# A change to a kernel

A Trainium2 kernel in raw Bass. Each change is traced through the code before it is run; then its result is given, and at the end why.

## The inputs

From the reference program:

~~~python
D_MODEL = 1024
BATCH = 1
SEQ = 512
DEPTH = 1
CHUNK = 64
N_HEADS = D_MODEL // 128
HEAD_DIM = 64
ATT_W = N_HEADS * HEAD_DIM
Q_BLOCK = 128
CONV_C = D_MODEL // 2
CONV_K = 31
PEER_HEADS = 8
PEER_DK = 128
PEER_DHALF = PEER_DK // 2
N_KEYS = 128
N_EXPERTS = N_KEYS * N_KEYS
PEER_TOPK = 16
PEER_BLOCK = 128
ALPHA = (2.0 * DEPTH) ** 0.25
BETA = (8.0 * DEPTH) ** -0.25
LN_EPS = 1e-5
SPLIT_SIZES = (ATT_W, ATT_W, ATT_W, N_HEADS, CONV_C, CONV_C, D_MODEL, D_MODEL)
IN_WIDTH = int(sum(SPLIT_SIZES))
kernel_name = "hybrid_fox_conformer_peer_block"
_drawn_inputs = setup_inputs
def setup_inputs(seed: int = 0) -> dict:
    key = jax.random.key(seed)
    ks = jax.random.split(key, 24)
    f32 = jnp.float32
    nrm = lambda k, shp: jax.random.normal(k, shp, f32)
    L, D = DEPTH, D_MODEL
    return {
        "x": nrm(ks[0], (BATCH, SEQ, D)),
        "c": nrm(ks[1], (BATCH, D)),
        "w_mod": nrm(ks[2], (L, D, 6 * D)) * (0.5 * D ** -0.5),
        "b_mod": nrm(ks[3], (L, 6 * D)) * 0.02,
        "w_in": nrm(ks[4], (L, D, IN_WIDTH)) * D ** -0.5,
        "b_f": jax.random.uniform(ks[5], (L, N_HEADS), f32, 1.0, 5.0),
        "conv_w": nrm(ks[6], (L, CONV_K, CONV_C)) * CONV_K ** -0.5,
        "conv_b": nrm(ks[7], (L, CONV_C)) * 0.02,
        "conv_ln_g": 1.0 + 0.02 * nrm(ks[8], (L, CONV_C)),
        "conv_ln_b": 0.02 * nrm(ks[9], (L, CONV_C)),
        "w_attn_out": nrm(ks[10], (L, ATT_W, D)) * (ATT_W ** -0.5 * BETA),
        "w_conv_out": nrm(ks[11], (L, CONV_C, D)) * (CONV_C ** -0.5 * BETA),
        "w_out": nrm(ks[12], (L, D, D)) * (D ** -0.5 * BETA),
        "ln1_g": 1.0 + 0.02 * nrm(ks[13], (L, D)),
        "ln1_b": 0.02 * nrm(ks[14], (L, D)),
        "peer_wq": nrm(ks[15], (L, D, PEER_HEADS * PEER_DK)) * D ** -0.5,
        "peer_sub_keys": nrm(ks[16], (L, 2, N_KEYS, PEER_DHALF)) * PEER_DHALF ** -0.5,
        "peer_u": nrm(ks[17], (L, N_EXPERTS, D)) * D ** -0.5,
        "peer_v": nrm(ks[18], (L, N_EXPERTS, D)) * BETA,
        "ln2_g": 1.0 + 0.02 * nrm(ks[19], (L, D)),
        "ln2_b": 0.02 * nrm(ks[20], (L, D)),
    }
def setup_inputs(seed=0):
    import zlib
    import numpy as np
    out = dict(_drawn_inputs(seed))
    spreads = {}
    factors = {'conv_b': 3.061, 'conv_ln_g': 3.967, 'conv_ln_b': 4.261, 'ln2_g': 2.835, 'ln2_b': 2.949}
    for name, (base, spread) in spreads.items():
        noise = np.random.default_rng([zlib.crc32(name.encode()), seed]).standard_normal(out[name].shape)
        drawn = base * np.exp(spread * noise) if base else spread * noise
        out[name] = __import__('jax').numpy.asarray(drawn.astype(out[name].dtype))
    for name, factor in factors.items():
        out[name] = (out[name] * factor).astype(out[name].dtype)
    return out
~~~

## The kernel

This version passes the check below. Parts that the changes do not touch are left out, as marked.

~~~python
from contextlib import ExitStack
import concourse.bass as bass
from concourse import mybir
F32 = mybir.dt.float32
F32R = mybir.dt.float32r
I32 = mybir.dt.int32
U32 = mybir.dt.uint32
ALU = mybir.AluOpType
ACT = mybir.ActivationFunctionType
AX = mybir.AxisListType.X
P = 128
D = 1024
T = 512
KD = D // P
TT = T // P
# ... lines 16 to 22 left out
PH = 8
NK = 128
TOPK = 16
MODT = 6 * D // P
EPS = 1e-5
ALPHA = 2.0 ** 0.25
NEG = -3.0e38
HALF = D // 2
C0, V0, F0, Q0, K0, G0 = 0, 8, 12, 13, 17, 21
Y0, O0, W0, NBLK = 37, 45, 53, 61
RAW = 4
SPL = 3
STREAM = [("mod", 0), ("mod", 8), ("mod", 1), ("mod", 9), ("w", 0), ("mod", 2), ("w", 1), ("mod", 10), ("w", 2)]
for _m in range(3, 8):
    STREAM += [("mod", _m), ("mod", _m + 8)]
for _n in range(3, NBLK):
    STREAM.append(("w", _n))
    if G0 <= _n < Y0 and (_n - G0) % 2 == 0:
        STREAM.append(("mod", (_n - G0) // 2 + 16))
    elif _n >= Y0:
# ... lines 43 to 50 stand in the diff
TN = TD * P
TB = 32
NTB = TN // TB
TOK = 4
WIDE = 8
NBT = P // TOK
NG = CH // GR
SLOTS = PH * TOPK
RING = 8
QUAD = 32
ORDER = (1, 2, 3, 0)
STEPS = (16, 16, 24, 24)
S_AT = (0, 16, 32, 56)
FILL = 8
SPILL = sum(STEPS)
BESIDE = (CH - SPILL) // GR
PRE = SPILL + FILL
PS = 8
VR = 4
# ... lines 70 to 77 stand in the diff
GATE_UNIT = [KD * GATE_LEAD + b * KD * (STEPS[2] - GATE_LEAD) // NBT for b in range(NBT)]
EXP_STEP = (10, 10, 16, 16)
SCATTERS = ((1,) * 6 + (26,), (1, 4, 1, 46), (1, 0))
ZEROS = 16
W_GROUP = BESIDE - 2
V_GROUP = W_GROUP + 1
ROW_GROUP = NG - 4
assert len(DOT_F) == FILL and len(DOT_G) == GR
assert sum(DOT_F) + sum(DOT_G) * V_GROUP == SLOTS
assert [sum(n) for n in LOWS] == [STEPS[0], STEPS[2]] and sum(ONES) * WIDE == P
def build(nc, x, cb, b_modc, w_modt, wblk, b_fc, conv_wc, conv_vec, keys_t, u_t, u_tab, v_tab, rows, out):
    with ExitStack() as ctx:
        KB = 1024
        base = (nc.sbuf_base + 31) // 32 * 32
        def sb(name, shape, dt, kb):
            return nc.alloc_sbuf_tensor_at(name, shape, dt, offset=base + int(kb * KB))
        def sem(name):
# ... lines 95 to 110 left out
        cvn_hi = sb("cvn_hi", [P, CT, T], F32R, 104)
        cvn_lo = sb("cvn_lo", [P, CT, T], F32R, 112)
        vals = sb("vals", [P, TT, AW], F32, 120)
        sg = sb("sg", [P, 2, T], F32, 128)
        rows1 = sb("rows1", [P, 3, D], F32, 120)
        hc = sb("hc", [P, CT, T + TAPS - 1], F32, 132)
        conv = sb("conv", [P, CT, T], F32, 141)
        ga = sb("ga", [P, KD, T], F32, 149)
        gb = sb("gb", [P, KD, T], F32, 165)
        xn = sb("xn", [P, TT, D], F32, 149)
        uraw = sb("uraw", [P, KD, T], F32, 165)
        attT = sb("attT", [P, AT, T], F32, 181)
        frow = sb("frow", [HEADS, 4, T], F32, 189)
        cs = sb("cs", [P, D], F32, 197)
        rbc = sb("rbc", [P, 4, T], F32, 189)
        qT = sb("qT", [P, PH, T], F32, 72)
        gelz = sb("gelz", [P, PS, TN], F32, 88)
# ... lines 128 to 134 stand in the diff
        selW = sb("selW", [P, SLOTS], F32, 190.5)
        zeros = sb("zeros", [P, HALF], F32, 132)
        ring = sb("ring", [P, RING, D], F32, 152)
        acc = sb("acc", [P, TT, D], F32, 184)
        gring = sb("gring", [P, 2, NTB, 4, TB], F32, 72)
        wf = sb("wf", [P, 2, TN], F32, 84)
        vhi = sb("vhi", [P, VR, HALF], F32R, 104)
        vlo = sb("vlo", [P, VR, HALF], F32R, 112)
        eh = sb("eh", [P, GR, TN], F32R, 120)
        el = sb("el", [P, GR, TN], F32R, 132)
        vraw = sb("vraw", [P, VR, HALF], F32, 144)
        eye = sb("eye", [P, QUAD, QUAD], F32, 0)
        gback = sb("gback", [P, 3, 2, TN], F32, 4)
        wT = sb("wT", [P, P], F32, 13)
        wz = sb("wz", [P, P, QUAD], F32, 16)
        xfin = sb("xfin", [P, TT, D], F32, 32)
        rows2 = sb("rows2", [P, 3, D], F32, 48)
# ... lines 152 to 156 left out
        cur = [201 * KB]
        def small(name, shape, dt):
            n = 4
            for s in shape[1:]:
                n *= s
            t = nc.alloc_sbuf_tensor_at(name, shape, dt, offset=base + cur[0])
# ... lines 163 to 165 left out
        iota = small("iota", [P, NK], F32)
        consts = small("consts", [P, P], F32)
        modc = small("modc", [P, MODT], F32)
        bmod = small("bmod", [P, MODT], F32)
        convw = small("convw", [P, CT, TAPS], F32)
        convv = small("convv", [P, 3, CT], F32)
        bf = small("bf", [HEADS, 1], F32)
        stats = small("stats", [P, TT, 2, 6], F32)
        mv = small("mv", [P, TT, 2], F32)
        sq = small("sq", [P, 4, TT], F32)
        att_s = small("att_s", [P, 4, TT], F32)
        idxN = small("idxN", [P, SLOTS], I32)
        idxT = small("idxT", [P, P], I32)
        own_g = small("own_g", [P, SLOTS], F32)
        own_a = small("own_a", [P, SLOTS], F32)
        tokI = small("tokI", [P, 2], I32)
        tokF = small("tokF", [P, 3], F32)
        assert cur[0] <= nc.sbuf_usable_end - base, cur[0]
# ... lines 184 to 191 stand in the diff
        sel = sb("sel", [P, 2, PH, TOPK], F32, 109.5)
# ... lines 193 to 200 stand in the diff
        x1_dram = nc.dram_tensor("x_after_first", [TT, P, D], F32, kind="Internal").ap()
        small_in = sem("small_in")
        x_in = [sem(f"x_in{t}") for t in range(TT)]
        c_in = sem("c_in")
        raw_in = [sem(f"raw_in{i}") for i in range(RAW)]
        raw_free = sem("raw_free")
        blk_hi = sem("blk_hi")
        blk_mm = sem("blk_mm")
        dch = sem("dch")
        ach = sem("ach")
        pch = sem("pch")
        const_r = sem("const_r")
        mask_r = sem("mask_r")
        cs_r = sem("cs_r")
        var_r = sem("var_r")
        dev_r = sem("dev_r")
# ... lines 217 to 269 left out
        eq_r = sem("eq_r")
        eqm_r = sem("eqm_r")
# ... lines 272 to 280 left out
        gt_sb = sem("gt_sb")
        stage_out = [sem(f"stage_out{i}") for i in range(2)]
# ... lines 283 to 314 left out
            def link(self, ins):
                self.n += 1
                ins.then_inc(self.s, 1)
                self.eng.wait_ge(self.s, self.n)
# ... lines 319 to 342 left out
        def z_wait(pe, n):
            last = [m for m in TILES if m < n and z_bank[m] == z_bank[n]]
            if last:
                m = last[-1]
                if m in by_dve:
                    pe.wait_ge(z_dve, by_dve.index(m) + 1)
                else:
                    pe.wait_ge(z_act, by_act.index(m) + 1)
# ... lines 351 to 353 left out
        def on_pool(c):
            return any(c - c0 - 2 in steps for c0, steps in zip(S_AT, SEARCHING))
        def low_before(c):
            theirs = sum(on_pool(i) for i in range(c))
# ... lines 358 to 360 left out
        def _(sp):
            sp.dma_start(cs[:], cb.broadcast_to([P, D])).then_inc(c_in, 16)
            for s in range(RAW):
                sp.dma_start(raw[:, s, :], w_modt[STREAM[s][1]]).then_inc(raw_in[s], 16)
                sp.dma_start(xres[:, s, :], x[s * P:(s + 1) * P, :]).then_inc(x_in[s], 16)
            for dst, src in ((bmod[:], b_modc), (bf[:], b_fc), (convw[:], conv_wc), (convv[:], conv_vec)):
                sp.dma_start(dst, src).then_inc(small_in, 16)
            def stream(s):
                kind, n = STREAM[s]
                if s >= RAW:
                    sp.wait_ge(raw_free, s - RAW + 1)
                sp.dma_start(raw[:, s % RAW, :], w_modt[n] if kind == "mod" else wblk[n]).then_inc(raw_in[s % RAW], 16)
            for s in range(RAW, len(STREAM)):
                stream(s)
            sp.wait_ge(const_r, 2)
            for side in range(2):
                sp.dma_start(keys[side * DH:(side + 1) * DH, side * NK:(side + 1) * NK],
                             keys_t[side]).then_inc(small_in, 16)
            def load_u(c):
                vector, pool_own = low_before(c - RAW + 1)
                need(sp, u_lo, vector)
                need(sp, u_lo_pool, pool_own)
                if c < RAW:
                    sp.wait_ge(raw_free, len(STREAM) - (len(STREAM) - 1 - c) % RAW)
                sp.dma_start(raw[:, c % RAW, :], u_t[c]).then_inc(u_in[c % RAW], 16)
            def load_v(g, k, half):
                n, c = half * GR + k, chunk(GR * g + k)
                need(sp, v_lo, 16 * g + n - VR + 1)
                src = v_half[c, half]
                sp.dma_start(vraw[:, n % VR, :], src).then_inc(v_in[n % VR], 16)
            def store_gel(m):
                sp.wait_ge(gel_r, 4 * m + 4)
                sp.dma_start(gel_dram[m], gelz[:, m % 2 * 4:m % 2 * 4 + 4, :]).then_inc(gel_out[m % 2], 16)
            def zero(z):
# ... lines 395 to 415 stand in the diff
                need(sp, w_mul, 4 * q - 4)
                c = chunk(4 * q)
                sp.dma_start(gring[:, q % 2].rearrange("p b f t -> p (b f t)"),
                             gates_dram[:, c // 4].rearrange("p b f -> p (b f)")).then_inc(g_in[q % 2], 16)
            def load_back(pr):
                m = chunk(2 * pr) // 4
                sp.wait_ge(u_mm, CH)
                sp.wait_ge(w_mul, 2 * pr - 4)
                sp.wait_ge(gel_out[m % 2], 16 * (m // 2 + 1))
                sp.dma_start(gback[:, pr % 3], gel_dram[m, :, 2 * (pr % 2):2 * (pr % 2) + 2, :]
                             ).then_inc(back_in[pr % 3], 16)
            for i in range(2):
                sp.wait_ge(stage_out[i], 16 * (LAID * NBT // 16))
            for k in range(VR):
                load_v(0, k, 0)
            load_u(PRE)
            sp.wait_ge(gate_add, 16 * SLOTS)
# ... lines 433 to 455 left out
            for g in range(NG):
                if g == ROW_GROUP:
                    sp.wait_ge(x1_out, 16)
                    sp.dma_start(xfin[:, 0:TD, :], x1_dram[1:TT].rearrange("t p d -> p t d")).then_inc(x1_in, 16)
                    sp.dma_start(xfin[:, TD, :], x1_dram[0]).then_inc(x1_in, 16)
                    for i in range(2):
                        sp.dma_start(rows2[:, 1 + i, :], rows[2 + i:3 + i].broadcast_to([P, D])).then_inc(fin_in, 16)
# ... lines 463 to 467 left out
            for i, t in enumerate((TD, 0, 1)):
                sp.wait_ge(y_p, i + 1)
                r = (t + 1) % TT * P
                sp.dma_start(out[r:r + P, :], xfin[:, t, :]).then_inc(y_out, 16)
            for half in range(2):
                sp.wait_ge(y_r, half + 1)
                cut = slice(half * HALF, (half + 1) * HALF)
                sp.dma_start(out[TD * P:TT * P, cut], xfin[:, TD - 1, cut]).then_inc(y_out, 16)
            sp.wait_ge(y_out, 16 * (TT + 1))
        @block.gpsimd
        def _(pool):
# ... lines 479 to 482 left out
            nc.gpsimd.iota(iota[:], pattern=[[1, NK]], base=0, channel_multiplier=0,
                           allow_small_or_imprecise_dtypes=True)
            nc.gpsimd.iota(tokI[:], pattern=[[0, 2]], base=0, channel_multiplier=1)
# ... lines 486 to 501 left out
            for i in range(2):
                pool.dma_start(rows1[:, 1 + i, :], rows[i:i + 1].broadcast_to([P, D])).then_inc(row_in, 16)
# ... lines 504 to 507 left out
            def gain_bias(dst, src, rows_of, t):
                ch.link(nc.gpsimd.tensor_tensor(src[:, t, :], src[:, t, :], rows_of[:, 1, :], ALU.mult))
                return nc.gpsimd.tensor_tensor(dst[:, t, :], src[:, t, :], rows_of[:, 2, :], ALU.add)
            pool.wait_ge(row_in, 32)
            for i, t in enumerate((3, 2)):
# ... lines 513 to 517 left out
            def gather(j):
                if j == 0:
                    pool.wait_ge(sel_r, TT)
                    pool.wait_ge(gt_mm, NBT * LAID)
# ... lines 522 to 529 left out
            def scatter(n):
# ... lines 531 to 533 left out
                if n % TOPK == 0:
                    need(pool, gate_add, 16 * n)
                pool.indirect_dma_start(
                    out=gates_flat, out_offset=bass.IndirectOffsetOnAxis(ap=selS[:, n:n + 1], axis=0),
                    in_=selW[:, n:n + 1], in_offset=None, compute_op=ALU.add).then_inc(gate_add, 16)
            for i in SEARCHING[0]:
                low_u(S_AT[0] + i + 2)
            scattered = 0
            for s in range(1, TT):
                for i, count in zip(SEARCHING[s], SCATTERS[s - 1]):
                    low_u(S_AT[s] + i + 2)
# ... lines 545 to 562 left out
            for i, t in enumerate((TD, 0, 1)):
                pool.wait_ge(xa_r, 6 + i + 1)
                nc.gpsimd.tensor_tensor(xfin[:, t, :], acc[:, t, :], rows2[:, 2, :], ALU.add).then_inc(y_p, 1)
        @block.scalar
        def _(act):
# ... lines 568 to 573 left out
            def root(done, ts=slice(0, TT)):
# ... lines 575 to 585 left out
            def scaled(dst, src, t):
                return nc.scalar.activation(dst[:, t, :], src[:, t, :], ACT.Identity, scale=sq[:, 2, t:t + 1],
# ... lines 588 to 599 left out
            for n in range(G0):
                if n > 1:
                    hi(n + 2)
                if n >= Q0:
                    act.wait_ge(blk_mm, n + 1)
                    dst = qa if n < K0 else ka
                    for r in range(2):
                        ins = nc.scalar.activation(dst[0:DH, 2 * ((n - Q0) % 4) + r, :],
# ... lines 608 to 693 left out
            for half in range(2):
                root(3 + half, slice(2 * half, 2 * half + 2))
# ... lines 696 to 719 left out
                    act.wait_ge(gel_out[m % 2], 16 * (m // 2))
                nc.scalar.activation(gelz[:, c % PS, :], bank[c % 2][:, 0:TN], ACT.Gelu_apprx_tanh).then_inc(gel_r, 1)
            def ahead(c):
                if c:
                    gelu(c - 1)
                if c + 2 < CH:
                    part_u(c + 2)
            def gates(l, b):
                n = NBT * l + b
                blk, t0 = n // (TB // TOK), b % (TB // TOK) * TOK
                s = blk % 2
                if n == 0:
                    act.wait_ge(zero_out, 16 * ZEROS)
                if t0 == 0 and blk > 1:
                    act.wait_ge(stage_out[s], 16 * (blk // 2))
                act.wait_ge(gt_mm, n + 1)
# ... lines 736 to 741 stand in the diff
                    if j == EXP_STEP[s]:
                        act.wait_ge(gate_sub, s + 1)
                        nc.scalar.activation(sel[:, 1, :, :], cv[:], ACT.Exp).then_inc(gate_exp, 1)
                    if s >= TT - LAID:
                        for b in range(NBT):
                            if GATE_UNIT[b] // KD == j:
                                gates(s - TT + LAID, b)
            part_u(0)
            part_u(1)
            for s in range(TT):
                selecting(s)
            def part_w(c, k):
                act.wait_ge(w_mul, c + 1)
                nc.scalar.activation(eh[:, k, :], wf[:, k % 2, :], ACT.Copy).then_inc(w_hi, 1)
            def part_v(g, n, last=False):
                act.wait_ge(v_in[n % VR], 16 * (4 * g + n // VR + 1))
# ... lines 758 to 760 left out
                hi_slot, _ = v_slot(n, last)
                nc.scalar.activation(hi_slot, vraw[:, n % VR, :], ACT.Copy).then_inc(v_hi, 1)
            for j in range(FILL):
                ahead(SPILL + j)
                if j == 4:
                    for i in range(2):
                        act.wait_ge(stage_out[i], 16 * (LAID * NBT // 16))
# ... lines 768 to 772 left out
            def group(g, last=False):
                for k in range(GR):
# ... lines 775 to 782 left out
                    if last and k == 6:
                        root(5, slice(TD, TT))
# ... lines 785 to 800 left out
            for i, t in enumerate((TD, 0, 1, 2)):
                if i:
                    root(5 + i, slice(t, t + 1))
# ... lines 804 to 808 left out
        def _(dve):
# ... lines 810 to 829 left out
            def bn(src, t, i):
                return nc.vector.bn_stats(stats[:, t, i, :], src[:, t, i * HALF:(i + 1) * HALF])
            def scales(last, roots, between=lambda: None, shift=True, ts=slice(0, TT), meanwhile=None):
# ... lines 833 to 837 left out
                nc.vector.tensor_scalar(sq[:, 0, ts], mv[:, ts, 1], EPS, None, ALU.add).then_inc(var_r, 1)
# ... lines 839 to 845 left out
                link(nc.vector.tensor_scalar(sq[:, 3, ts], sq[:, 3, ts], -0.5, 1.5, ALU.mult, ALU.add))
# ... lines 847 to 850 left out
            def scaled(dst, src, t):
                return nc.vector.tensor_scalar(dst[:, t, :], src[:, t, :], mv[:, t, 0:1], sq[:, 2, t:t + 1],
                                               ALU.subtract, ALU.mult)
            def centred(dst, src, rows_of, t):
                return nc.vector.scalar_tensor_tensor(out=dst[:, t, :], in0=src[:, t, :], scalar=mv[:, t, 0:1],
                                                      in1=rows_of[:, 1, :], op0=ALU.subtract, op1=ALU.mult)
            def finished(dst, src, rows_of, t, cut=slice(0, D)):
                return nc.vector.scalar_tensor_tensor(out=dst[:, t, cut], in0=src[:, t, cut],
                                                      scalar=sq[:, 2, t:t + 1], in1=rows_of[:, 2, cut],
                                                      op0=ALU.mult, op1=ALU.add)
# ... lines 861 to 864 left out
            def bias(m, n, one):
                link(nc.vector.tensor_tensor(modc[:, m:m + n], modc[:, m:m + n], bmod[:, m:m + n], ALU.add))
                if one:
                    link(nc.vector.tensor_scalar(modc[:, m:m + n], modc[:, m:m + n], 1.0, None, ALU.add))
# ... lines 869 to 878 left out
            link(nc.vector.tensor_scalar(bmod[:, 8:16], bmod[:, 8:16], 1.0, None, ALU.add))
            until(2)
            for kd in range(KD + 1):
                if kd < KD:
# ... lines 883 to 886 left out
                    nc.vector.tensor_tensor(both, both, bmod[:, kd:kd + 9:8], ALU.add).then_inc(mod_r, 1)
# ... lines 888 to 891 left out
            def tap(j):
                k, i = taps[j]
                if k == 0:
                    nc.vector.tensor_scalar(conv[:, i, :], hc[:, i, 0:T], convw[:, i, 0:1], convv[:, 0, i:i + 1],
                                            ALU.mult, ALU.add).then_inc(conv_d, 1)
                else:
                    dve.wait_ge(conv_d, j - DC + 1)
                    nc.vector.scalar_tensor_tensor(out=conv[:, i, :], in0=hc[:, i, k:k + T],
                                                   scalar=convw[:, i, k:k + 1], in1=conv[:, i, :],
                                                   op0=ALU.mult, op1=ALU.add).then_inc(conv_d, 1)
            until(3)
            for n in range(G0):
                if n > 1:
                    until(n + 2)
                if n == F0:
                    dve.wait_ge(blk_mm, n + 1)
                    nc.vector.tensor_scalar(frow[:, 2, :], bank[z_bank[n]][0:HEADS, :], bf[:, 0:1], None,
                                            ALU.add).then_inc(f_log, 1)
                    dve.wait_ge(f_log, 1)
                    nc.vector.memset(frow[:, 1, :], 1.0).then_inc(z_dve, 1)
                elif n == Q0 + 1:
# ... lines 913 to 915 left out
                    link(nc.vector.tensor_tensor_scan(frow[:, 0, :], frow[:, 1, :], frow[:, 2, :], 0.0,
                                                      ALU.mult, ALU.add))
# ... lines 918 to 922 left out
                elif n < V0 and (n - C0) % 2 == 1:
                    i = (n - C0) // 2
                    dve.wait_ge(const_r, 1)
                    dve.wait_ge(z_act, by_act.index(n) + 1)
# ... lines 927 to 934 left out
            def score_max(h, q):
                dve.wait_ge(s_mm, 4 * h + q + 1)
                w = P * (q + 1)
                nc.vector.tensor_tensor_reduce(out=bank[4 + q % 2][:, 0:w], in0=bank[4 + q % 2][:, 0:w],
                                               in1=mask[:, T - w:T], scale=1.0, scalar=-NEG, op0=ALU.add,
# ... lines 940 to 971 left out
            def diagonals(dst, m0):
                for m in range(KD):
                    last = nc.vector.tensor_scalar(dst[:, m, :], ident[:], modc[:, m0 + m:m0 + m + 1], None, ALU.mult)
# ... lines 975 to 990 left out
            nc.vector.tensor_scalar(rbc[:, 0, :], bank[5][:, :], EPS, None, ALU.add).then_inc(conv_v, 1)
# ... lines 992 to 995 left out
            link(nc.vector.tensor_scalar(rbc[:, 3, :], rbc[:, 3, :], -0.5, 1.5, ALU.mult, ALU.add))
# ... lines 997 to 1009 left out
            for j in range(4):
# ... lines 1011 to 1013 left out
                for r in range(2):
                    nc.vector.tensor_tensor(ga[:, 2 * j + r, :], ga[:, 2 * j + r, :], gb[:, 2 * j + r, :],
                                            ALU.add).then_inc(m_raw, 1)
# ... lines 1017 to 1021 left out
            def gate_row(dst, banks, n):
                dve.wait_ge(g_mm, n)
                for half in range(2):
                    last = nc.vector.tensor_scalar(dst[:, half * HALF:(half + 1) * HALF], bank[banks + half][:, :],
                                                   float(CC), 1.0, ALU.mult, ALU.add)
# ... lines 1027 to 1032 left out
            def gate_bank(t, half):
                cut = slice(half * HALF, (half + 1) * HALF)
# ... lines 1035 to 1039 left out
            def plus_x(t, half):
                cut = slice(half * HALF, (half + 1) * HALF)
                return nc.vector.scalar_tensor_tensor(out=xres[:, t, cut], in0=xres[:, t, cut], scalar=ALPHA,
                                                      in1=outg[:, t, cut], op0=ALU.mult, op1=ALU.add)
# ... lines 1044 to 1075 left out
            scales(last, 3, ts=slice(0, 2))
            scaled(xn, xres, 0).then_inc(xn_r, 1)
            for i, t in enumerate((3, 2)):
# ... lines 1079 to 1081 left out
            scales(last, 4, ts=slice(2, 4))
# ... lines 1083 to 1124 left out
            both = [(h, s) for h in range(PH) for s in range(2)]
            heads = range(PH)
            def select(s):
                t = ORDER[s]
                lays = s - TT + LAID
                made = [0, 0]
                def beside(point):
                    if lays >= 0 and point == 1:
                        transposed(s - 1)
                    lows, ones = LOWS[lays >= 0][point], ONES[point] if lays >= 0 else 0
                    for i in range(max(lows, ones)):
                        if i < ones:
                            one_hots(lays, made[1])
                            made[1] += 1
                        if i < lows:
                            low_u(S_AT[s] + made[0] + 2)
                            made[0] += 1
                beside(0)
                dve.wait_ge(sc_mm, s + 1)
                best([bank[4 + h // 2][:, (h % 2) * 256 + e * NK:(h % 2) * 256 + (e + 1) * NK] for h, e in both],
                     [sv[:, h, e, :] for h, e in both], [si[:, h, e, :] for h, e in both],
                     [sc2[:, 2 * h + e, :] for h, e in both], beside, sc_read)
                link(nc.vector.tensor_copy(sif[:], si[:]))
                if s == 0:
                    first = si[:, :, 0, :].bitcast(I32)
                    parts = selI[:].rearrange("p r (h k) -> p r h k", k=TOPK)
                    nc.vector.tensor_scalar(parts[:, 0], first, 2, None, ALU.logical_shift_right)
                    link(nc.vector.tensor_scalar(parts[:, 1], first, 3, None, ALU.bitwise_and))
                    link(nc.vector.tensor_copy(sel[:], parts))
                    link(nc.vector.tensor_scalar(sel[:, 1, :, :], sel[:, 1, :, :], float(TB), None, ALU.mult))
                    nc.vector.scalar_tensor_tensor(out=sif[:, :, 0, :], in0=sel[:, 0, :, :], scalar=float(4 * TN),
                                                   in1=sel[:, 1, :, :], op0=ALU.mult, op1=ALU.add)
                    link(nc.vector.tensor_scalar(sif[:, :, 1, :], sif[:, :, 1, :], float(NK * TN), tokF[:, 2:3],
# ... lines 1158 to 1172 stand in the diff
                     [pos[:, h, :] for h in heads], [cand2[:, h, :] for h in heads], lambda point: None)
                beside(7)
                nc.vector.tensor_copy(posf[:], pos[:])
# ... lines 1176 to 1203 stand in the diff
                weights = {0: selW, TT - 1: own_g}
                numbers = {0: selS, TT - 1: idxN}
                to = weights[s][:].rearrange("p (h k) -> p h k", k=TOPK) if s in weights else sel[:, 1, :, :]
                last = nc.vector.tensor_tensor(to, sel[:, 1, :, :],
                                               gsum[:, 1, :].unsqueeze(2).broadcast_to([P, PH, TOPK]), ALU.mult)
                if s in numbers:
# ... lines 1210 to 1215 stand in the diff
                    nc.vector.tensor_copy(idxT[:], bank[2][:, 0:P]).then_inc(selT_sb, 1)
                    return
                nc.vector.tensor_copy(selT[:, 2, :], bank[2][:, P:2 * P])
                link(nc.vector.tensor_copy(selI[:, 0, :], bank[2][:, 0:P]))
                link(nc.vector.tensor_scalar(selI[:, 1, :], selI[:, 0, :], NK - 1, None, ALU.bitwise_and))
                link(nc.vector.tensor_scalar(selI[:, 0, :], selI[:, 0, :], NK.bit_length() - 1, None,
                                             ALU.logical_shift_right))
                link(nc.vector.tensor_copy(selT[:, 0:2, :], selI[:]))
                nc.vector.nop().then_inc(selT_sb, 1)
            def one_hots(l, o):
                shape = [P, WIDE, NK]
                n = P // WIDE * l + o
                if n == 0:
                    dve.wait_ge(xs_r, 2)
                need(dve, gt_mm, 2 * (n - BUFS) + 2)
                row = one[n % BUFS]
                part = slice(o * WIDE, (o + 1) * WIDE)
                keys_of = iota[:].unsqueeze(1).broadcast_to(shape)
                link(nc.vector.tensor_tensor(row[:, 1], selT[:, 0, part].unsqueeze(2).broadcast_to(shape), keys_of,
                                             ALU.is_equal))
                nc.vector.tensor_tensor(row[:, 0], selT[:, 1, part].unsqueeze(2).broadcast_to(shape), keys_of,
                                        ALU.is_equal)
                nc.vector.tensor_tensor(row[:, 1], row[:, 1], selT[:, 2, part].unsqueeze(2).broadcast_to(shape),
                                        ALU.mult).then_inc(one_r, 1)
            nc.vector.tensor_scalar(tokI[:, 1:2], tokI[:, 1:2], TB.bit_length() - 1, None, ALU.logical_shift_right)
            link(nc.vector.tensor_scalar(tokI[:, 0:1], tokI[:, 0:1], TB - 1, None, ALU.bitwise_and))
            link(nc.vector.tensor_copy(tokF[:, 0:2], tokI[:]))
            link(nc.vector.tensor_scalar(tokF[:, 2:3], tokF[:, 1:2], float(4 * TB), tokF[:, 0:1],
                                         ALU.mult, ALU.add))
# ... lines 1245 to 1248 left out
            def weigh(g, k):
                n = GR * g + k
                c, q, pr = chunk(n), n // 4, n // 2
                if g < BESIDE:
                    dve.wait_ge(gel_r, c + 1)
                    src = gelz[:, c % PS, :]
                else:
                    dve.wait_ge(back_in[pr % 3], 16 * ((pr - BESIDE * GR // 2) // 3 + 1))
                    src = gback[:, pr % 3, c % 2, :]
# ... lines 1258 to 1260 left out
                nc.vector.tensor_tensor(wf[:, k % 2, :].rearrange("p (b t) -> p b t", t=TB),
                                        src.rearrange("p (b t) -> p b t", t=TB),
# ... lines 1263 to 1277 left out
            def add(g, half, first):
                for t in range(TD):
                    wait_sum(g, half, t)
                    need(dve, pv_add, 2 * TD * g + TD * half + t - 2 * TD + 1)
                    dst = acc[:, t, half * HALF:(half + 1) * HALF]
                    src = pv_bank(g, half, t)[:, :]
                    if first:
                        nc.vector.tensor_copy(dst, src).then_inc(pv_add, 1)
                    else:
                        nc.vector.tensor_tensor(dst, dst, src, ALU.add).then_inc(pv_add, 1)
            def residual(t, half):
                cut = slice(half * HALF, (half + 1) * HALF)
                dve.wait_ge(pv_add, 2 * TD * (NG - 2))
                link(nc.vector.tensor_tensor(acc[:, t, cut], acc[:, t, cut], rows2[:, 0, cut], ALU.mult))
                return nc.vector.scalar_tensor_tensor(out=xfin[:, t, cut], in0=xfin[:, t, cut], scalar=ALPHA,
                                                      in1=acc[:, t, cut], op0=ALU.mult, op1=ALU.add)
            def gated(g, t, half):
                cut = slice(half * HALF, (half + 1) * HALF)
# ... lines 1296 to 1298 left out
            def gated_sum(g, t, half):
                cut = slice(half * HALF, (half + 1) * HALF)
                dve.wait_ge(pv_add, 2 * TD * g + TD * half + t + 1)
                return nc.vector.tensor_tensor(xfin[:, t, cut], xfin[:, t, cut], acc[:, t, cut], ALU.add)
# ... lines 1303 to 1311 left out
            def own_rows(half):
                cut = slice(half * HALF, (half + 1) * HALF)
                link(nc.vector.tensor_tensor(acc[:, TD, cut], bank[6 + half][:, :], rows2[:, 0, cut], ALU.mult))
                link(nc.vector.scalar_tensor_tensor(out=xfin[:, TD, cut], in0=xfin[:, TD, cut], scalar=ALPHA,
                                                    in1=acc[:, TD, cut], op0=ALU.mult, op1=ALU.add))
                return bn(xfin, TD, half)
            def group(g, first=False, last=False):
                for k in range(GR):
                    if k == 0:
                        if last:
                            gated_tiles(g - 1, 1)
                        elif first is not True:
                            add(g - 1, 1, first == "second")
# ... lines 1325 to 1341 left out
                    if last and k == 5:
                        scales(own_rows(1), 5, ts=slice(TD, TT), meanwhile=lambda: centred(acc, xfin, rows2, TD))
# ... lines 1344 to 1346 left out
                    if g < V_GROUP:
                        for _ in range(DOT_G[k]):
# ... lines 1349 to 1354 left out
                else:
                    add(g, 0, first is True)
                for k in range(GR):
# ... lines 1358 to 1368 left out
                    if g == W_GROUP and k == 4:
                        dve.wait_ge(u_mm, CH)
                        nc.vector.tensor_tensor(eye[:], iota[:, 0:QUAD].unsqueeze(2).broadcast_to([P, QUAD, QUAD]),
                                                iota[:, 0:QUAD].unsqueeze(1).broadcast_to([P, QUAD, QUAD]),
# ... lines 1373 to 1376 left out
                    if g == W_GROUP and k > 5:
                        for i in (2 * k - 12, 2 * k - 11):
                            part = slice(i * QUAD, (i + 1) * QUAD)
                            nc.vector.tensor_tensor(wz[:, part, :],
                                                    wT[:, part].unsqueeze(2).broadcast_to([P, QUAD, QUAD]),
# ... lines 1382 to 1385 left out
            for j in range(FILL):
# ... lines 1387 to 1389 left out
                for _ in range(DOT_F[j]):
                    dot(next(dots))
                if j == 4:
                    for i in range(2):
                        dve.wait_ge(stage_out[i], 16 * (LAID * NBT // 16))
# ... lines 1395 to 1405 left out
            for t in range(TD):
                gated(NG - 1, t, 1)
                scales(last_sum(t, 1), 6 + t, shift=t < TD - 1, ts=slice(t, t + 1),
                       meanwhile=lambda: centred(acc, xfin, rows2, t))
            for half in range(2):
                finished(xfin, acc, rows2, TD - 1, slice(half * HALF, (half + 1) * HALF)).then_inc(y_r, 1)
        @block.tensor
        def _(pe):
# ... lines 1414 to 1435 left out
            def tile(n, o):
                low_ready(n)
                for kd in range(KD):
                    w = slice(kd * P, (kd + 1) * P)
# ... lines 1440 to 1442 left out
            def side_by_side(n, count, before, banks_read):
                low_ready(n)
                pe.wait_ge(u_raw, banks_read)
                for kd in range(KD):
                    pe.wait_ge(a_lo, before + kd + 1)
                    for i in range(count):
                        if kd == 0 and i:
                            low_ready(n + i)
                        w = slice(kd * P, (kd + 1) * P)
# ... lines 1452 to 1456 left out
            def rows_block(n, b, o0, blocks=1, tile_done=None):
                for i in range(blocks):
                    low_ready(n + i)
                for t in range(TT):
                    for kk in range(2 * blocks):
                        kd = 2 * b + kk
                        s = (n + kk // 2) % SPL
                        w = slice(kk % 2 * HALF, (kk % 2 + 1) * HALF)
                        c = slice(t * P, (t + 1) * P)
# ... lines 1466 to 1479 left out
            def scores(h, q):
                pe.wait_ge(z_act, by_act.index(K0 + h // 2) + 1)
# ... lines 1482 to 1519 left out
            def branch_block(n, j, src_hi, src_lo, first):
                low_ready(n)
                for r in range(2):
                    for k in range(AT):
                        pe.wait_ge(part_lo, first + k + 1)
                        w = slice((r * AT + k) * P, (r * AT + k + 1) * P)
# ... lines 1526 to 1572 left out
            for h in range(2, PH):
# ... lines 1574 to 1576 left out
            pe.wait_ge(z_act, len(by_act) + PH)
            def first_product(c, kds=range(KD)):
# ... lines 1579 to 1584 left out
                for kd in kds:
                    w = slice(kd * P, (kd + 1) * P)
# ... lines 1587 to 1590 left out
            def retrieval_scores(s):
                t = ORDER[s]
                need(pe, sc_read, s)
                for h in range(PH):
# ... lines 1595 to 1597 left out
            def sel_T(s):
# ... lines 1599 to 1601 left out
                need(pe, gt_sb, NBT * (s - TT + LAID))
                for r in range(2 if ORDER[s] else 1):
                    src = sel[:, r, :, :].rearrange("p h k -> p (h k)")
                    last = nc.tensor.transpose(bank[2][:, r * P:(r + 1) * P], src, ident[:])
                last.then_inc(selT_mm, 1)
            def token_gates(l, b):
                n = NBT * l + b
                pe.wait_ge(one_r, n // 2 + 1)
                need(pe, gt_sb, n - 1)
# ... lines 1611 to 1613 left out
                for j in range(TOK):
                    i = n % 2 * TOK + j
# ... lines 1616 to 1618 left out
            def selecting(s):
                lays = s - TT + LAID
                for unit in range(STEPS[s] * KD):
                    if lays >= 0:
                        if unit == SEL_UNIT:
                            sel_T(s - 1)
                        for b in range(NBT):
                            if GATE_UNIT[b] == unit:
# ... lines 1627 to 1629 left out
                    first_product(S_AT[s] + unit // KD, (unit % KD,))
# ... lines 1631 to 1638 left out
            pe.wait_ge(gt_sb, NBT * LAID)
            def second_product(g, k, half):
# ... lines 1641 to 1643 left out
                for t in range(TD):
                    if k == 0:
                        need(pe, pv_add, 2 * TD * (g - 1) + TD * half + t + 1)
                    c = slice(t * P, (t + 1) * P)
# ... lines 1648 to 1665 left out
            def beside(g, half, k):
                r = g - V_GROUP
                four = 0 <= r < 2
                first = 4 * r if r < 2 else 8 + 3 * (r - 2)
                if 0 <= r and (k in (3, 7) if half == 0 or four else k == 4):
                    i = first + 2 * half + (k == 7)
                    if i < QUAD:
                        quad(i)
            def group(g, last=False):
                for k in range(GR):
# ... lines 1676 to 1681 left out
                    beside(g, 0, k)
                if g == ROW_GROUP:
                    pe.wait_ge(g_row, 2)
                if not last:
                    for k in range(GR):
# ... lines 1687 to 1691 left out
                        beside(g, 1, k)
# ... lines 1693 to 1695 left out
            for t in range(TD):
                c = slice(t * P, (t + 1) * P)
# ... lines 1698 to 1704 left out
def kernel(**inputs):
# ... lines 1706 to 1742 left out
    for name, arr in arrays.items():
        arr = np.ascontiguousarray(arr)
        feeds[f"in_{name}_dram"] = arr
        args.append(nc.dram_tensor(f"in_{name}_dram", arr.shape, _mybir.dt.from_np(arr.dtype), kind="ExternalInput").ap())
# ... lines 1747 to 1750 left out
~~~

## The check

Each version is built for the chip and then run in the instruction-level simulator with its race detector on. The run must end, and the outputs must be finite and agree with the reference within bounds. A version can fail by a data race, a semaphore race, a deadlock, NaN or inf, wrong values, a read of memory that it has not written, or a refusal by the build. The simulator fills memory that was never written with NaN and refuses most reads of bytes that still belong to an earlier tile.

## Change 1, to the kernel above

~~~diff
--- before.py
+++ after.py
@@ -43,8 +43,22 @@
         STREAM.append(("mod", _n - Y0 + 24))
 AT_STREAM = {e: s for s, e in enumerate(STREAM)}
 TAPS_AHEAD = 5
-RECTS = [(0, 1, 16), (1, 1, 8), (2, 2, 5), (4, 4, 3), (8, 8, 1)]
-NCAND = sum(na * nb for _, na, nb in RECTS)
+RECTS = [[(0, 1, 0, 4), (1, 1, 0, 2), (2, 2, 0, 1)],
+         [(0, 1, 4, 4), (1, 1, 2, 2), (2, 2, 1, 1), (4, 4, 0, 1)],
+         [(0, 1, 8, 4), (1, 1, 4, 2), (2, 2, 2, 2), (4, 2, 1, 1), (8, 4, 0, 1)],
+         [(0, 1, 12, 4), (1, 1, 6, 2), (2, 1, 4, 1), (4, 1, 2, 1), (6, 2, 1, 1), (12, 4, 0, 1)]]
+PAIRS = [[(a + i, b + j) for a, na, b, nb in part for i in range(na) for j in range(nb)] for part in RECTS]
+LISTED = [pair for part in PAIRS for pair in part]
+NCAND = len(LISTED)
+RANKS = TOPK // len(RECTS)
+WITHIN = [sum(len(part) for part in PAIRS[:g + 1]) for g in range(len(RECTS))]
+assert sorted(LISTED) == [(a, b) for a in range(TOPK) for b in range(TOPK) if (a + 1) * (b + 1) <= TOPK]
+assert all(LISTED.index((i, j)) < n for n, (a, b) in enumerate(LISTED)
+           for i in range(a + 1) for j in range(b + 1) if (i, j) != (a, b))
+assert all((a + 1) * (b + 1) > RANKS * g for g in range(len(RECTS)) for a, b in PAIRS[g])
+assert all((a, b) in LISTED[:WITHIN[g]] for g in range(len(RECTS)) for a, b in LISTED if (a + 1) * (b + 1) <= RANKS * (g + 1))
+PIECES = [(0, 0, 8), (1, 0, 8), (2, 0, 4), (2, 4, 4), (3, 0, 4), (3, 4, 4)]
+NP = len(PIECES)
 CH = NK
 GR = 8
 TD = TT - 1
@@ -70,8 +84,8 @@
 DOT_F = (0, 0, 0, 1, 1, 2, 2, 2)
 DOT_G = (3, 3, 3, 3, 3, 3, 3, 3)
 SEARCHING = ((0, 1, 2, 3, 4, 5, 7), (0, 1, 2, 3, 4, 5, 7), (4, 5, 7, 8), (4, 5))
-LOWS = ((1, 1, 1, 1, 1, 1, 1, 1, 1, 1, 1, 1, 1, 1, 1, 1, 0), (1, 2, 1, 3, 1, 2, 1, 1, 1, 2, 1, 2, 1, 2, 1, 2, 0))
-ONES = (0, 2, 0, 2, 0, 2, 1, 1, 1, 1, 1, 1, 1, 1, 1, 1, 0)
+LOWS = ((1, 1, 1, 1, 1, 1, 1, 1, 1, 1, 1, 1, 1, 1, 2), (1, 2, 1, 3, 1, 2, 1, 2, 1, 2, 1, 2, 1, 2, 2))
+ONES = (0, 2, 0, 2, 0, 2, 1, 1, 1, 1, 1, 1, 1, 1, 2)
 LAID = TD - 1
 BUFS = 4
 SEL_UNIT, GATE_LEAD = 12, 4
@@ -128,7 +142,7 @@
         x2s = sb("x2s", [P, D], F32, 100)
         sc2 = sb("sc2", [P, 2 * PH, NK], F32, 112)
         stage = sb("stage", [P, 2, NK, TB], F32, 120)
-        eq = sb("eq", [P, 2, TOPK, NCAND], F32, 192)
+        eq = sb("eq", [P, 2, TOPK * NCAND], F32, 192)
         selT = sb("selT", [P, 3, P], F32, 199)
         one = [sb(f"one{i}", [P, 2, WIDE, NK], F32, 152 + 8 * i) for i in range(BUFS)]
         selS = sb("selS", [P, SLOTS], I32, 190)
@@ -184,8 +198,9 @@
         mask = sb("mask", [P, T], F32, 85.5)
         keys = sb("keys", [P, 2 * NK], F32, 104)
         sv = sb("sv", [P, PH, 2, TOPK], F32, 105)
-        si = sb("si", [P, PH, 2, TOPK], U32, 106)
-        sif = sb("sif", [P, PH, 2, TOPK], F32, 107)
+        si = sb("si", [P, PH, 2, TOPK], U32, 107)
+        sif = sb("sif", [P, PH, 2, TOPK], F32, 106)
+        both_of = sb("both_of", [P, 2 * PH, 2, TOPK], F32, 105)
         cv = sb("cv", [P, PH, TOPK], F32, 108)
         pos = sb("pos", [P, PH, TOPK], U32, 108.5)
         posf = sb("posf", [P, PH, TOPK], F32, 109)
@@ -193,8 +208,9 @@
         gsum = sb("gsum", [P, 2, PH], F32, 110.5)
         selI = sb("selI", [P, 2, P], I32, 111)
         cand = sb("cand", [P, PH, NCAND], F32, 184)
-        cand2 = sb("cand2", [P, PH, NCAND], F32, 186)
-        ecand = sb("ecand", [P, PH, NCAND], F32, 188)
+        ecand = sb("ecand", [P, PH, NCAND], F32, 184 + PH * NCAND * 4 / KB)
+        cand_all = sb("cand_all", [P, 2 * PH, NCAND], F32, 184)
+        cand2 = sb("cand2", [P, PH, NCAND], F32, 188)
         gates_flat = nc.dram_tensor("gates_by_key", [NTB * P * NK * TB, 1], F32, kind="Internal").ap()
         gates_dram = gates_flat.rearrange("(p q b f) o -> p q b (f o)", p=P, q=NK // 4, b=NTB)
         gel_dram = nc.dram_tensor("gelu_ahead", [SPILL // 4, P, 4, TN], F32, kind="Internal").ap()
@@ -395,21 +411,12 @@
                 per = NK // 4 // ZEROS
                 sp.dma_start(gates_dram[:, z * per:(z + 1) * per, 0:P // TB, :].rearrange("p q b f -> p q (b f)"),
                              zeros[:].unsqueeze(1).broadcast_to([P, per, HALF])).then_inc(zero_out, 16)
-            STORE_AT = {S_AT[TT - LAID + l] + GATE_UNIT[8 * k + 7] // KD + 6: (l, k)
-                        for l in range(LAID) for k in range(P // TB)}
-            def store_gates(l, k):
-                blk = P // TB * l + k
-                sp.wait_ge(gt_sb, 8 * (blk + 1))
-                sp.dma_start(gates_dram[:, :, P // TB + blk, :],
-                             stage[:, blk % 2].rearrange("p (q f) t -> p q (f t)", f=4)).then_inc(stage_out[blk % 2], 16)
             for c in range(PRE):
                 load_u(c)
                 if c == 1:
                     sp.wait_ge(zero_r, 1)
                 if 0 < c <= ZEROS:
                     zero(c - 1)
-                if c in STORE_AT:
-                    store_gates(*STORE_AT[c])
                 if c % 4 == 3 and 0 < c // 4 <= SPILL // 4:
                     store_gel(c // 4 - 1)
             def load_g(q):
@@ -736,6 +743,10 @@
                 nc.scalar.activation(stage[:, s, :, t0:t0 + TOK].rearrange("p i t -> p t i"),
                                      bank[2 + b % 2][:, :].rearrange("p (t i) -> p t i", t=TOK),
                                      ACT.Copy).then_inc(gt_sb, 1)
+                if t0 == TB - TOK:
+                    act.wait_ge(gt_sb, n + 1)
+                    act.dma_start(gates_dram[:, :, P // TB + blk, :],
+                                  stage[:, s].rearrange("p (q f) t -> p q (f t)", f=4)).then_inc(stage_out[s], 16)
             def selecting(s):
                 for j in range(STEPS[s]):
                     ahead(S_AT[s] + j)
@@ -1158,15 +1169,14 @@
                                                  ALU.mult, ALU.add))
                 else:
                     link(nc.vector.tensor_scalar(sif[:, :, 0, :], sif[:, :, 0, :], float(NK), None, ALU.mult))
-                for src, dst in ((sv, cand), (sif, ecand)):
-                    off = 0
-                    for a, na, nb in RECTS:
-                        shape = [P, PH, na, nb]
-                        last = nc.vector.tensor_tensor(
-                            dst[:, :, off:off + na * nb].rearrange("p h (a b) -> p h a b", b=nb),
-                            src[:, :, 0, a:a + na].unsqueeze(3).broadcast_to(shape),
-                            src[:, :, 1, 0:nb].unsqueeze(2).broadcast_to(shape), ALU.add)
-                        off += na * nb
+                off = 0
+                for a, na, b, nb in [rect for part in RECTS for rect in part]:
+                    shape = [P, 2 * PH, na, nb]
+                    last = nc.vector.tensor_tensor(
+                        cand_all[:, :, off:off + na * nb].rearrange("p g (a b) -> p g a b", b=nb),
+                        both_of[:, :, 0, a:a + na].unsqueeze(3).broadcast_to(shape),
+                        both_of[:, :, 1, b:b + nb].unsqueeze(2).broadcast_to(shape), ALU.add)
+                    off += na * nb
                 link(last)
                 beside(6)
                 best([cand[:, h, :] for h in heads], [cv[:, h, :] for h in heads],
@@ -1176,28 +1186,35 @@
                 link(nc.vector.tensor_copy(gsum[:, 1, :], cv[:, :, 0]))
                 nc.vector.tensor_tensor(cv[:], cv[:], gsum[:, 1, :].unsqueeze(2).broadcast_to([P, PH, TOPK]),
                                         ALU.subtract).then_inc(gate_sub, 1)
-                def compare(h):
-                    shape = [P, TOPK, NCAND]
-                    nc.vector.tensor_tensor(eq[:, h % 2], posf[:, h, :].unsqueeze(2).broadcast_to(shape),
-                                            iota[:, 0:NCAND].unsqueeze(1).broadcast_to(shape),
+                def piece(i):
+                    g, h0, nh = PIECES[i]
+                    shape = [P, nh, RANKS, WITHIN[g]]
+                    eqs = eq[:, i % 2, 0:nh * RANKS * WITHIN[g]].rearrange("p (h k c) -> p h k c", h=nh, k=RANKS)
+                    return shape, eqs, slice(h0, h0 + nh), slice(g * RANKS, (g + 1) * RANKS)
+                def compare(i):
+                    shape, eqs, hs, ks = piece(i)
+                    nc.vector.tensor_tensor(eqs, posf[:, hs, ks].unsqueeze(3).broadcast_to(shape),
+                                            iota[:, 0:shape[3]].unsqueeze(1).unsqueeze(1).broadcast_to(shape),
                                             ALU.is_equal).then_inc(eq_r, 1)
-                def numbered(h):
-                    dve.wait_ge(eq_r, 8 * s + (h + 1))
-                    nc.vector.tensor_tensor(eq[:, h % 2], eq[:, h % 2],
-                                            ecand[:, h, :].unsqueeze(1).broadcast_to([P, TOPK, NCAND]),
+                def numbered(i):
+                    shape, eqs, hs, ks = piece(i)
+                    dve.wait_ge(eq_r, NP * s + (i + 1))
+                    nc.vector.tensor_tensor(eqs, eqs, ecand[:, hs, 0:shape[3]].unsqueeze(2).broadcast_to(shape),
                                             ALU.mult).then_inc(eqm_r, 1)
+                def summed(i):
+                    shape, eqs, hs, ks = piece(i)
+                    dve.wait_ge(eqm_r, NP * s + (i + 1))
+                    link(nc.vector.tensor_reduce(sel[:, 0, hs, ks], eqs, AX, ALU.add))
                 compare(0)
                 compare(1)
                 numbered(0)
-                for h in heads:
-                    beside(8 + h)
-                    if h + 1 < PH:
-                        numbered(h + 1)
-                    dve.wait_ge(eqm_r, 8 * s + (h + 1))
-                    link(nc.vector.tensor_reduce(sel[:, 0, h, :], eq[:, h % 2], AX, ALU.add))
-                    if h + 2 < PH:
-                        compare(h + 2)
-                beside(16)
+                for i in range(NP):
+                    beside(8 + i)
+                    if i + 1 < NP:
+                        numbered(i + 1)
+                    summed(i)
+                    if i + 2 < NP:
+                        compare(i + 2)
                 dve.wait_ge(gate_exp, s + 1)
                 link(nc.vector.tensor_reduce(gsum[:, 0, :], sel[:, 1, :, :], AX, ALU.add))
                 link(nc.vector.reciprocal(gsum[:, 1, :], gsum[:, 0, :]))
@@ -1210,6 +1227,7 @@
                     link(last)
                     last = nc.vector.tensor_copy(numbers[s][:].rearrange("p (h k) -> p h k", k=TOPK), sel[:, 0, :, :])
                 last.then_inc(sel_r, 1)
+                beside(14)
             def transposed(s):
                 dve.wait_ge(selT_mm, s)
                 if ORDER[s] == 0:
~~~

### Trace

1. Hunks in diff order.
- `RECTS`, `PAIRS`, `LISTED`, `NCAND`, `RANKS`, `WITHIN`, `PIECES`, `NP` and four asserts: candidate pairs regrouped by rank.
- `LOWS`, `ONES`: 17 points become 15.
- `eq` becomes flat, at 192.
- `si` moves to 107, `sif` to 106; `both_of` spans 105 to 107.
- `ecand` follows `cand`, `cand_all` covers both, `cand2` moves to 188.
- SP loses `STORE_AT` and `store_gates`; ACT's `gates` gains a wait on `gt_sb` and a DMA incrementing `stage_out[s]`.
- One run of additions fills `cand_all`.
- `compare`, `numbered` and `summed` work on 6 pieces with `eq_r`, `eqm_r`.
- `beside(14)` comes after the `sel_r` increment.

2. Do the asserts hold? The parts have 4+2+2=8, 4+2+2+4=12, 4+2+4+2+4=16 and 4+2+1+1+2+4=14 pairs. `NCAND`=50 and `WITHIN`=[8,20,36,50]. The rows have 16, 8, 5, 4, 3, 2, 2, 2 and eight single entries, also 50. Lowest products in parts 1 to 3 are 5, 9 and 13, above 4, 8 and 12. Products up to 4 number 8, up to 8 number 20, up to 12 number 35, all inside the prefix; (3,3) is the extra one in part 2. Predecessors precede: (3,3) follows (2,3) and (3,2), (6,1) follows (5,1) and (6,0), (2,4) follows (2,3) and (1,4). The asserts pass.

3. Is a truncated comparison correct? Both score lists are sorted, so (a,b) has (a+1)(b+1)-1 predecessors of at least equal value, all listed earlier. Zero-based rank r needs (a+1)(b+1) <= r+1. Ranks 4g to 4g+3 therefore lie in the first `WITHIN[g]` entries. Rounded addition preserves the order, and a first-match tie agrees with list order. No selected position is missed.

4. Do the byte ranges collide? `sv` is 1024 bytes at 105, `sif` 1024 at 106, `si` 1024 at 107, and `cv` begins at 108. `both_of` has 16*2*16*4=2048 bytes, so groups 0..7 are `sv` and 8..15 are `sif`. `cand` has 8*50*4=1600 bytes; `ecand` begins at 185.5625 and ends at 187.125. `cand_all` has 3200 bytes with the same split. `cand2` runs from 188 to 189.5625, below `selS` at 190. `eq` uses 6400 bytes, 192 to 198.25, below `selT` at 199.

5. Are sources complete before the first read of `both_of`? For s=0, the `sif[:, :, 0, :]` write is unlinked but the following `sif[:, :, 1, :]` write is linked. The Trainium skill states VectorE is strict FIFO, so completion of the later linked instruction covers the earlier one. For s>0, both writes to `sif` are linked. `sv` comes from `best`, ahead of them. The additions end in `link(last)` before `best` or `numbered` reads.

6. Are the new operands legal? The additions use [P,16,na,nb], three free dimensions like the old [P,PH,na,nb]. `compare` uses [P,nh,4,W]; its three access patterns also have three free dimensions, with zero steps for broadcasts. Reduction along X leaves [P,nh,4], matching `sel[:, 0, hs, ks]`. Piece sizes are 256, 640, 576, 576, 800 and 800, within the 800 floats per buffer.

7. Are the `eq` slots reused safely? At s=0, compares 0 and 1 give `eq_r`=2; `numbered(0)` needs 1 and `numbered(1)` needs 2. `summed(0)` waits for `eqm_r` 1 and is linked before `compare(2)` overwrites slot 0. At i=3, `numbered(4)` waits for 5, given by `compare(4)` after `summed(2)`. At i=5 no later piece is issued. Six increments per pass match `NP * s`; for s=3, the last wait is 24. This closes on the semaphore values.

8. Do the work points still cover everything? `LOWS` sums are 14+2=16 and 24; `ONES` sums to 16, so 16*8=128. Points 8..13 are in the loop and 14 is last. For s=2, point 13 finishes one-hot 13 and low chunk 55. Chunk 55's high part is made by ACT at j=21. Gates for j=20 reach b=27, needing one-hot 13, which precedes the low there. At point 14, one-hot 14 precedes chunk 56, whose ACT step j=22 follows gate b=28. One-hot 15 precedes chunk 57, whose step j=23 follows b=30. `gate_exp` at j=16 needs the already issued `gate_sub`. No cycle appears.

9. Does the ACT store read a complete stage? For b=7, n=7 and t0=28: the wait is `gt_sb` >= 8, then block 0 goes to index 4. For b=15, n=15 stores block 1 after 16. For n=16, block 2 waits `stage_out[0]` >= 16 before overwriting slot 0. The last, n=63, stores block 7 at index 11 of NTB=12. Each slot gets four DMAs, 64 increments, equal to the SP, ACT and DVE waits `16 * (LAID * NBT // 16)`. Each later DMA on a slot follows the previous DMA's wait, so no count is ambiguous.

10. Does removing the SP store leave a DRAM or SBUF access open? SP waits for both `stage_out` counts before `load_v` and later gate loads. `vraw` from 144 overlaps `stage`, and that wait protects it. Zero stores cover blocks 0..3, while ACT writes 4..11. The `zeros` buffer's overlap with `stage` is guarded by `zero_out` at n=0. HWDGE from ACT is legal by the Trainium skill.

11. What did the old position of `sel_r` order indirectly? `sel_T(s)` writes PSUM bank 2, where even gates also sit, and its printed `gt_sb` wait is `NBT * (s - TT + LAID)`: 0 for s=2 and 32 for s=3. Formerly all low chunks, including ACT's j=23, preceded `sel_r`. Now chunk 55 or 79 is the last before it, proving only gates through b=27.

12. For `sel_T(2)`, unit 12 of `selecting(3)` follows units 8..11, the first part of product 57. Chunk 57's low half is on DVE and follows ACT's j=23, after gate b=30. The left-out product waits for that low half by its role. For `sel_T(3)`, the call is in omitted PE lines. Token gate n=63 waits only `gt_sb` >= 62, which excludes n=62 in bank 2. If the call precedes product 80, a bank-2 overlap is possible; after product 80, reuse of its bank requires `gelu(78)` at j=23, after b=30. The deciding line is absent, so this remains a risk, not a finding.

13. Can the earlier final `sel_r` expose other memory? `gather` additionally waits `gt_mm` 64, covering all reads of `one` before `ring`. `selT` is read by the last one-hots; its next printed writer is on DVE, after them and after a later `link`. `sel` stays unmodified by `beside(14)`. These close.

14. The ranking, addresses, piece counts, staging DMA and work order all close on printed lines. The riskiest new access is the final transpose into bank 2 after the earlier `sel_r`; its placement is omitted. For the visible `sel_T(2)`, product 57 before `if unit == SEL_UNIT` supplies the order. The forecast is a pass, with a possible PSUM race as the remaining alternative.

Verdict before the run: it passes the check (chance of passing: 74 in 100).

### Result

The version read memory that it had not written, or went out of bounds.

~~~text
RuntimeError: Attempt to read data for sbuf tensor both_of_135 (id: 92) accessed memory that's potentially conflicting with
  - sv_132 (line 107, 
~~~

## Trying a fix

The message refuses a read of `both_of_135` (id 92) because its bytes may conflict with `sv_132`; it is cut after "line 107, ", so any further names and what that number refers to are not shown. The line `both_of = sb("both_of", ...)` places a separate tensor over 105 to 107 KB. `best` writes the scores through `sv`, and the index arithmetic writes through `sif`. The first addition then reads `both_of`, through which nothing was written. Equal addresses do not transfer ownership, so step 4's byte arithmetic was not enough. The next slip is identical: additions write `cand_all`, then `best` reads `cand` and `numbered` reads `ecand`. A repair must make each of these reads go through the allocation that last wrote its bytes. Making the halves views keeps the joined additions, whereas copies would add work and splitting them would undo the change.

~~~diff
--- before.py
+++ after.py
@@ -198,8 +198,8 @@
         mask = sb("mask", [P, T], F32, 85.5)
         keys = sb("keys", [P, 2 * NK], F32, 104)
-        sv = sb("sv", [P, PH, 2, TOPK], F32, 105)
+        both_of = sb("both_of", [P, 2 * PH, 2, TOPK], F32, 105)
+        sv = both_of[:, 0:PH, :, :]
         si = sb("si", [P, PH, 2, TOPK], U32, 107)
-        sif = sb("sif", [P, PH, 2, TOPK], F32, 106)
-        both_of = sb("both_of", [P, 2 * PH, 2, TOPK], F32, 105)
+        sif = both_of[:, PH:2 * PH, :, :]
         cv = sb("cv", [P, PH, TOPK], F32, 108)
         pos = sb("pos", [P, PH, TOPK], U32, 108.5)
@@ -208,7 +208,7 @@
         gsum = sb("gsum", [P, 2, PH], F32, 110.5)
         selI = sb("selI", [P, 2, P], I32, 111)
-        cand = sb("cand", [P, PH, NCAND], F32, 184)
-        ecand = sb("ecand", [P, PH, NCAND], F32, 184 + PH * NCAND * 4 / KB)
         cand_all = sb("cand_all", [P, 2 * PH, NCAND], F32, 184)
+        cand = cand_all[:, 0:PH, :]
+        ecand = cand_all[:, PH:2 * PH, :]
         cand2 = sb("cand2", [P, PH, NCAND], F32, 188)
         gates_flat = nc.dram_tensor("gates_by_key", [NTB * P * NK * TB, 1], F32, kind="Internal").ap()
~~~

Every printed write and read of the scores, indices and candidates now goes through `both_of` or `cand_all`. Addresses, shapes and semaphore counts stay the same, so no space total changes. The printed uses only index the four names, which a view allows; a left-out use needing a tensor handle is a small risk. The larger one is the earlier `sel_r`: the last transpose into bank 2 may meet the gate copy for n=62, a race the first fault could have hidden. Chance of passing: 78 in 100.

The patched version passed the check.

The run confirms that views of `both_of` and `cand_all` pass the check; it tested both hunks together, and the patched version was not run on a chip. The patch keeps the joined additions and gives up no overlap, but addresses, instructions and order are as before: it quiets the ownership check. No refusal over `cand_all`, `cand` or `ecand` was ever seen. Where the try says that the indices go through `both_of`, this holds for the converted ones in `sif`; the raw ones stay in `si`, an allocation of its own. The forecast's bank 2 risk rests on left-out lines; no race was reported. No other place to mend shows in the printed lines.

## Why change 1 failed

The deciding rule, that most reads of bytes still belonging to an earlier tile are refused, comes from the check's text and the message. The earlier kernel looped over `((sv, cand), (sif, ecand))`, so each read used the name that wrote the bytes. On the printed lines only the checker objects: the Trainium skill's SBUF page makes an operand a start address with step/count pairs, which both versions share. The chip was not run.

The trace in hindsight. Step 4 took correct addresses as enough. Step 5 asked only whether the writes finish before the read, not under which name they were made. The check's sentence on bytes that still belong to an earlier tile, set beside three separate `sb(...)` calls and no printed write through `both_of`, pointed to the refusal before the run. Step 4's note on `cand_all`, "with the same split", passed over the reverse case, written as one name and read as two others.

Step 13 closed ordering, and step 14 closed ranking, addresses, piece counts, the staging DMA and work order; neither asked which allocation had written the bytes. Step 14 picked the bank 2 transpose as the riskiest access and still forecast a pass. That possible PSUM overlap, which step 12 left open, rests on lines that the patch does not touch, and the patched version passed the check. The counts in steps 2, 7, 8 and 9 hold.

To carry over. When a change lays a second allocation over live buffers, check for each read, by the new name or by the old ones, that its bytes were written through the allocation it reads. For this check, views of one allocation keep one owner, while separate allocations at equal offsets do not.
